# A change to a kernel

A Trainium2 kernel in raw Bass. Each change is traced through the code before it is run; then its result is given, and at the end why.

## The inputs

From the reference program:

~~~python
D_MODEL = 1024
BATCH = 1
SEQ = 256
DEPTH = 2
SC_WIDTH = D_MODEL // 2
SC_KERNEL = 3
MLA_HEADS = 8
MLA_NOPE = 64
MLA_ROPE = 32
MLA_V = 64
MLA_Q_RANK = 384
MLA_KV_RANK = 256
ROPE_BASE = 10000.0
Q_BLOCK = 128
IN_COLS = 3 * SC_WIDTH + MLA_Q_RANK + MLA_KV_RANK + MLA_ROPE
MIX_WIDTH = SC_WIDTH + MLA_HEADS * MLA_V
CONF_KERNEL = 31
CONF_WIDTH = D_MODEL
D_FF = 4 * D_MODEL
N_EVEN = (DEPTH + 1) // 2
N_ODD = DEPTH // 2
EPS = 1e-6
DEPTH_2 = 1
HEAD_DIM = 64
ROPE_THETA = 10000.0
NORM_EPS = 1e-6
NEG_INF = -1e30
DIFF_HEADS = 4
DIFF_V_DIM = 2 * HEAD_DIM
DIFF_WIDTH = DIFF_HEADS * DIFF_V_DIM
NSA_HEADS = 8
NSA_KV_GROUPS = 2
NSA_HEADS_PER_GROUP = NSA_HEADS // NSA_KV_GROUPS
NSA_WIDTH = NSA_HEADS * HEAD_DIM
KV_COLS = NSA_KV_GROUPS * HEAD_DIM
CMP_BLOCK = 32
CMP_STRIDE = 16
CMP_HIDDEN = 4 * HEAD_DIM
SLC_BLOCK = 64
SLC_TOPK = 16
WINDOW = 512
NSA_Q_BLOCK = 64
N_BRANCHES = 3
MIX_WIDTH_2 = DIFF_WIDTH + NSA_WIDTH
_drawn_inputs = setup_inputs
def setup_inputs(seed=0):
    out = dict(first_inputs(seed))
    for name, value in second_inputs(seed + 1).items():
        if name != "x":
            out[name + "_2"] = value
    return out
def setup_inputs(seed=0):
    import zlib
    import numpy as np
    out = dict(_drawn_inputs(seed))
    spreads = {}
    factors = {'even_q_norm': 8.0,
     'even_kv_norm': 7.534,
     'odd_b_pw1': 3.904,
     'odd_ln_b': 4.138,
     'lambda_q1_2': 200.0,
     'lambda_q2_2': 8.0,
     'lambda_k2_2': 8.0,
     'diff_subln_2': 3.244,
     'k_cmp_pos_2': 64.0,
     'v_cmp_pos_2': 4.585,
     'ffn_post_norm_2': 3.014,
     'lambda_k1_2': 8.0,
     'k_cmp_w1_2': 5.223,
     'k_cmp_w2_2': 5.025}
    for name, (base, spread) in spreads.items():
        noise = np.random.default_rng([zlib.crc32(name.encode()), seed]).standard_normal(out[name].shape)
        drawn = base * np.exp(spread * noise) if base else spread * noise
        out[name] = jnp.asarray(drawn.astype(out[name].dtype))
    for name, factor in factors.items():
        out[name] = (out[name] * factor).astype(out[name].dtype)
    return out
~~~

## The kernel

This version passes the check below. Parts that the changes do not touch are left out, as marked.

~~~python
from contextlib import ExitStack
import numpy as np
import concourse.bass as bass
from concourse import mybir
F32 = mybir.dt.float32
F32R = mybir.dt.float32r
BF16 = mybir.dt.bfloat16
I32 = mybir.dt.int32
ALU = mybir.AluOpType
ACT = mybir.ActivationFunctionType
AX = mybir.AxisListType.X
ds = bass.ds
P = 128
T = 256
M = T // P
D = 1024
KD = D // P
# ... lines 18 to 24 left out
MLP_BLOCKS = 4096 // 512
TAPS = 31
CONV_PAD = TAPS // 2
FFT = 128
# ... lines 29 to 32 left out
HD = 64
# ... lines 34 to 52 left out
def shape_constants():
# ... lines 54 to 74 left out
    half = np.arange(1, FFT // 2)
# ... lines 76 to 84 left out
    both = np.arange(FFT) < FFT - 2
    for i, (first, end) in enumerate(SPANS):
# ... lines 87 to 105 left out
FIRST = {}
_n = 0
for _name, _count in STAGES:
    FIRST[_name] = _n
# ... lines 110 to 113 left out
class Steps:
    def __init__(self, eng, sem):
        self.eng, self.sem, self.count, self.turn, self.per = eng, sem, 0, None, 0
    def link(self, ins):
        self.count += 1
        ins.then_inc(self.sem, 1)
        self.eng.wait_ge(self.sem, self.count if self.turn is None else self.turn * self.per + self.count)
    def enter(self, turn, per):
        self.turn, self.per, self.at = turn, per, self.count
# ... lines 123 to 125 left out
        self.turn = None
def two_blocks(nc, a, out):
    with ExitStack() as ctx:
# ... lines 129 to 131 left out
        def S(name):
            if name not in sems:
                sems[name] = ctx.enter_context(nc.semaphore(name))
            return sems[name]
# ... lines 136 to 139 left out
        act_hl = sb("act_hl", [P, KD, 2 * T], F32R)
        hl2 = sb("hl2", [P, 5, 2 * T], F32R)
        nrm = sb("nrm", [P, M, D])
# ... lines 143 to 146 left out
        st = sb("st", [P, 192])
# ... lines 148 to 167 left out
        qT, kT1 = nrm[:, :, :].rearrange("p m (h t) -> p (m h) t", h=4), AR(2048, NH, T)
# ... lines 169 to 180 left out
        taps_w = AR(4864, D, p=TAPS)
        rawb = AR(5888, 2048)
        sel_raw = AR(7936, 2, P)
        pq = AR(8192, 2, D)
# ... lines 185 to 189 left out
        zb = AR(0, 8, T)
        eb = AR(7152, 8, T)
# ... lines 192 to 204 left out
        t1, t2 = nrm[:, 0, :], nrm[:, 1, :]
        kcv = hl2[:, :, :].rearrange("p a b -> p (a b)")[:, 0:1088].rearrange("p (a i w) -> p a i w", a=2, i=2)
        vsel = nrm[:, 1, 0:512].rearrange("p (h d) -> p h d", h=8)
        pcT = nrm[:, 1, 512:768]
        pcm = nrm[:, 1, 768:1024].rearrange("p (m h n) -> p m h n", m=2, h=8)
        pc = nrm[:, 0, 0:256].rearrange("p (a h m n) -> p a h m n", a=2, h=4, m=2)
        hidrep = nrm[:, 0, 256:512].rearrange("p (c h n) -> p c h n", c=2, h=8)
        hid_kv = nrm[:, 0, 512:632]
        hidc, hidv = (hid_kv[:, 60 * i:60 * i + 60].rearrange("p (c n) -> p c n", c=2) for i in range(2))
        hid_th = nrm[:, 0, 640:760]
        hpre = nrm[0:67, 1, 512:1024].rearrange("p (a n) -> p a n", a=2)
        kcT = nrm[:, 0, 896:926]
# ... lines 217 to 224 left out
        ssh = st[:, 144:148]
        ssx = st[:, 160:164]
        rs_post, rs_pre = st[:, 150:152], st[:, 152:154]
        eps_next = st[:, 168:170]
        SCALE_LATER = (1, 3)
        junk = AR(0, M, D)
        one_row = AR(2048, P, p=1)
        ss = st[:, 0:2]
        rstd = st[:, 2:4]
        mhalf = st[:, 4:12]
        ss4, rs4 = st[:, 12:16], st[:, 16:20]
        mv = st[:, 20:24].rearrange("p (m c) -> p m c", m=2)
        bns = st[:, 24:48].rearrange("p (m h c) -> p m h c", m=2, h=2)
        ss8, rs8 = st[:, 48:56], st[:, 56:64]
        nmx = [st[:, 72 + 4 * i:76 + 4 * i] for i in range(2)]
# ... lines 240 to 245 stand in the diff
        crs = st[:, 128:144]
        VC = {}
        r = 0
        for name, n in (("ln_g", 8), ("ln_b", 8), ("sc", 12), ("kpos", 16), ("vpos", 16)):
            VC[name] = r
            r += n
        VROWS = r
        def vcol(name, i, n=1):
            return col[:, 0, VC[name] + i:VC[name] + i + n]
        ps = ctx.enter_context(nc.psum_tensor("ps", [P, 8, 512], F32))
        ACC, UP = 0, 4
        TURN_BANK = (ACC, ACC, ACC, ACC, UP, ACC)
        PW_BANKS = ((4, 5), (1, 3), (4, 5), (4, 5))
        SPEC = 6
        def tall_out(bank, m, width=1024):
            return ps[:, bank + 2 * m:bank + 2 * m + 2, :].rearrange("p b n -> p (b n)")[:, 0:width]
        def turned(bank, k0, n):
            v = ps[:, bank:bank + 4, :].rearrange("p b (h t) -> p (b h) t", h=2)
# ... lines 264 to 269 stand in the diff
            return turned_tile(bank, m, k0 // 4)[:, k0 % 4:k0 % 4 + n, :]
        def score_bank(u):
            return UP if u < DH else ACC + 2 - 2 * (u % 2)
        def kcv_of(par, part):
            return kcv[64 * par:64 * par + 64, :, part, 0:256]
        def turned_windows(par):
            return ps[64 * par:64 * par + 64, ACC + 2:ACC + 4, :].rearrange("p a (i q) -> p a i q", q=2)[:, :, :, par]
# ... lines 277 to 283 left out
        pw2 = view_k(a["odd_w_pw2"][0])
# ... lines 285 to 294 left out
        for j, (k, n) in enumerate(TALL_K):
            piece[FIRST["w_in_tall"] + j] = (n, A_COLS, [w_in[:, k:k + n, 3 * SCW:3 * SCW + A_COLS]])
        UQ_K = [(0, 2), (2, 1)]
        for j, (k, n) in enumerate(UQ_K):
            piece[FIRST["w_uq"] + j] = (n, NH * QKD, [w_uq[:, k:k + n, :]])
        piece[FIRST["w_ukv"]] = (2, 1024, [w_ukv])
        for name, w in (("w_out", w_out), ("pw2", pw2), ("w_out_2", w_out_2)):
# ... lines 302 to 308 left out
        for c, (n0, n) in enumerate(W2C):
            for j in range(4):
                k0, kn, c0, cn = (4 * (j % 2), 4, n0 + 512 * (j // 2), 512) if c == 2 else (2 * j, 2, n0, n)
                piece[FIRST["w_in_2"] + 4 * c + j] = (kn, cn, [w_in_2[:, k0:k0 + kn, c0:c0 + cn]])
# ... lines 313 to 333 left out
        with nc.Block() as block:
            @block.sync
            def _(sp):
                def load(n):
# ... lines 338 to 341 left out
                    for i, src in enumerate(srcs):
# ... lines 343 to 384 left out
                def load_in_loop(n, i, per, src, cols=None):
                    slot = n % RING if per == 4 else (n - FIRST["ffn"]) % FF_RING
                    sp.wait_ge(S("w_split"), i * per + (n - (RING if per == 4 else FF_RING) + 1))
# ... lines 388 to 433 left out
                def gate_up(n, i, turn):
                    for h in range(2):
                        for g, w in enumerate((w_gate, w_up)):
# ... lines 437 to 452 left out
            def _(gp):
                me = Steps(gp, S("pool_step"))
                cursor = [0]
                def hi(n):
# ... lines 457 to 460 left out
                    gp.tensor_scalar(w_hi[slot_of(n)][:, 0:w], raw[slot_of(n)][:, 0:w], 1.0, 0.0,
                                     ALU.mult, ALU.add).then_inc(S("w_hi"), 1)
# ... lines 463 to 466 left out
                def hi_in_loop(n, turn, per):
                    each = landed_at(n + per) - landed_at(n)
                    gp.wait_ge(S(f"landed{slot_of(n)}"), turn * each + landed_at(n))
                    gp.wait_ge(S("pe_piece"), turn * per + (n - back(n) + 1))
                    gp.sem_inc(S("pool_turn"), 1)
                    gp.tensor_scalar(w_hi[slot_of(n)][:, :], raw[slot_of(n)][:, :], 1.0, 0.0,
                                     ALU.mult, ALU.add).then_inc(S("w_hi"), 1)
                def rsqrt(dst, src, parts, sem):
                    for c0, c1, scale in parts:
                        me.link(gp.tensor_scalar(src[:, c0:c1], src[:, c0:c1], scale, EPS, ALU.mult, ALU.add))
# ... lines 477 to 483 left out
                def row_rsqrt(dst, sums, m, eps=EPS):
# ... lines 485 to 487 left out
                    me.link(gp.tensor_scalar(h, h, sums[:, 2 * m + 1:2 * m + 2], eps, ALU.add, ALU.add))
                    gp.tensor_tensor(dst[:, m:m + 1], h, mhalf[:, 0:1], ALU.pow).then_inc(S("rstd"), 1)
                def next_eps(m):
# ... lines 491 to 493 left out
                    me.link(gp.tensor_scalar(h, h, ssx[:, 2 * m + 1:2 * m + 2], EPS, ALU.add, ALU.add))
# ... lines 495 to 497 left out
                def bias_low(i, dst):
                    gp.wait_ge(S("bias_hi"), i + 1)
                    gp.wait_ge(S("w_hi"), cursor[0])
                    gp.tensor_tensor(dst[64:P, :], rawb[64:P, 1024 * i:1024 * i + 1024], dst[64:P, :].bitcast(F32),
                                     ALU.subtract).then_inc(S("bias_lo"), 1)
                    gp.wait_ge(S("bias_lo"), i + 1)
                def boundary(s, last):
                    hi_until(last + 1)
                    if s == 2:
# ... lines 507 to 513 stand in the diff
                        row_rsqrt(rs_pre, ssx, 0)
                    gp.wait_ge(S("normed"), all_normed - 2)
                    if s == 4:
                        hi_until(last + 3)
                        row_rsqrt(rs_post, ssh, 1, eps[1])
                        hi_until(last + 4)
                        row_rsqrt(rs_pre, ssx, 1)
                    else:
                        hi_until(last + 2)
# ... lines 523 to 527 left out
                        cursor[0] = min(last + 4, FIRST["ffn"] + 2) + 1
                        gp.wait_ge(S("w_hi"), cursor[0])
                def first_rsqrt(m):
# ... lines 531 to 533 left out
                    me.link(gp.tensor_scalar(h, h, ssx[:, 2 * m + 1:2 * m + 2], EPS, ALU.add, ALU.add))
                    gp.tensor_tensor(rs_pre[:, m:m + 1], h, mhalf[:, 0:1], ALU.pow).then_inc(S("rstd"), 1)
# ... lines 536 to 555 left out
                hi_until(FIRST["pw2"] + 3)
                for m in range(M):
                    gp.wait_ge(S("ln_stats"), m + 1)
                    me.link(gp.tensor_scalar(ss[:, m:m + 1], mv[:, m, 1:2], EPS, None, ALU.add))
                    gp.tensor_tensor(rstd[:, m:m + 1], ss[:, m:m + 1], mhalf[:, 0:1], ALU.pow)\
                        .then_inc(S("ln_rstd"), 1)
# ... lines 562 to 569 left out
                with gp.Fori(0, FF_BLOCKS - 2) as i:
                    for j in range(3):
# ... lines 572 to 577 left out
                        gp.tensor_scalar(w_hi[slot_of(q)][:, :], raw[slot_of(q)][:, :], 1.0, 0.0,
                                         ALU.mult, ALU.add).then_inc(S("w_hi"), 1)
# ... lines 580 to 584 left out
            def _(dve):
                me = Steps(dve, S("dve_step"))
                link = me.link
                tt, stt, tsc = dve.tensor_tensor, dve.scalar_tensor_tensor, dve.tensor_scalar
                cursor = [0]
                def lo(n, turn=0, per=0):
                    w = width_of(n)
                    dve.wait_ge(S("w_hi"), turn * per + n + 1)
                    tt(w_lo[slot_of(n)][:, 0:w], raw[slot_of(n)][:, 0:w],
                       w_hi[slot_of(n)][:, 0:w].bitcast(F32), ALU.subtract).then_inc(S("w_split"), 1)
# ... lines 595 to 610 left out
                def piece_done(n, turn=0, per=0):
                    dve.wait_ge(S("pe_piece"), turn * per + n + 1)
                def act_lo(src, k0, n, count, scale=1.0):
                    dve.wait_ge(S("act_hi"), count)
                    dst, high = act_hl[:, k0:k0 + n, T:2 * T], act_hl[:, k0:k0 + n, 0:T].bitcast(F32)
                    if scale == 1.0:
                        tt(dst, src, high, ALU.subtract).then_inc(S("act_lo"), 1)
                    else:
                        stt(dst, src, scale, high, ALU.mult, ALU.subtract).then_inc(S("act_lo"), 1)
                norms, rsts, outs, ssqs = [0], [0], [0], [0]
                his = [0]
                def next_rstd():
                    rsts[0] += 1
                    dve.wait_ge(S("rstd"), rsts[0])
                half = (slice(0, 512), slice(512, D))
# ... lines 626 to 644 left out
                def pre_tile(m, g):
# ... lines 646 to 649 left out
                    for h in half:
                        stt(nrm[:, m, h], x[:, m, h], rs_pre[:, m:m + 1], gain[g % 4][:, h], ALU.mult, ALU.mult)\
                            .then_inc(S("normed"), 1)
                def post_add_pre(s, m, g):
# ... lines 654 to 657 left out
                    for i, h in enumerate(half):
# ... lines 659 to 661 left out
                        stt(nrm[:, m, h], x[:, m, h], rs_pre[:, m:m + 1], gain[g % 4][:, h], ALU.mult, ALU.mult)\
                            .then_inc(S("normed"), 1)
                def low_tile(m, bank):
                    n = TILE_STEP[m]
                    for k0 in range(0, KD, n):
                        his[0] += 1
                        dve.wait_ge(S("act_hi"), his[0])
                        k = slice(k0, k0 + n)
                        tt(act_hl[:, k, T + m * P:T + (m + 1) * P], turned_part(bank, m, k0, n),
                           act_hl[:, k, m * P:(m + 1) * P].bitcast(F32), ALU.subtract).then_inc(S("act_lo"), 1)
# ... lines 672 to 701 left out
                def rope(dst, src, cos, sin, ta, tb, half):
                    idx = (slice(None),) * (len(dst.shape) - 1)
                    first, second = idx + (slice(0, half),), idx + (slice(half, 2 * half),)
# ... lines 705 to 712 left out
                def first_norm(m):
                    next_rstd()
                    for i, h in enumerate(half):
                        dve.wait_ge(S("gain_row"), i + 1)
                        stt(nrm[:, m, h], x[:, m, h], rs_pre[:, m:m + 1], ps[:, ACC + 2 + i, :], ALU.mult, ALU.mult)\
                            .then_inc(S("normed"), 1)
# ... lines 719 to 728 left out
                dve.wait_ge(S("cols"), 1)
# ... lines 730 to 737 left out
                for i, quarter in enumerate((0.25, 0.0)):
                    turns = rt[:, 2 + i:3 + i, 0:32].rearrange("p o (m f) -> p (o m) f", m=2)
# ... lines 740 to 746 left out
                    tsc(red, red, -3.1415925, None, ALU.max).then_inc(S("angles"), 1)
# ... lines 748 to 783 left out
                for i, (k, n) in enumerate(((0, 2), (2, 2), (4, 1))):
                    dve.wait_ge(S("lat_hi"), i + 1)
                    tt(hl2[:, k:k + n, T:2 * T], turned(ACC, k, n), hl2[:, k:k + n, 0:T].bitcast(F32),
                       ALU.subtract).then_inc(S("lat_lo"), 1)
# ... lines 788 to 859 left out
                act_lo(gate_b[:, 2:4, :], 2, 2, his[0])
# ... lines 861 to 864 left out
                def mlp(n0, s):
                    blocks = MLP_BLOCKS * s
                    def square(i):
                        for j in range(2):
                            dve.wait_ge(S("half_copied"), 6 + 2 * blocks + 2 * i + j + 1)
                            c = slice(2 * j, 2 * j + 2)
                            link(tt(htmp[:, c, :], ps[:, UP + 2 * j:UP + 2 * j + 2, 0:T], htmp[:, c, :], ALU.add))
                            stt(hb[:, c, :], htmp[:, c, :], 0.0, htmp[:, c, :], ALU.max, ALU.mult)\
                                .then_inc(S("hidden"), 1)
                    def hidden_lo(i, dst=hl2):
                        for j in range(2):
                            dve.wait_ge(S("hid_hi"), 2 * blocks + 2 * i + j + 1)
                            c = slice(2 * j, 2 * j + 2)
                            tt(dst[:, c, T:2 * T], hb[:, c, :], dst[:, c, 0:T].bitcast(F32), ALU.subtract)\
# ... lines 879 to 894 left out
                    hidden_lo(MLP_BLOCKS - 1, act_hl)
# ... lines 896 to 898 left out
                def gated(b):
                    for m in range(M):
                        dve.wait_ge(S("gate_tanh"), 2 * b + m + 1)
                        stt(nrm[:, m, T * b:T * b + T], eg[:, m, :], 1.0, ps[:, PW_BANKS[b][m], 0:T], ALU.add, ALU.mult)\
                            .then_inc(S("u"), 1)
                def filtered(b):
                    for i, blks in enumerate((slice(0, 2), slice(2, 3))):
# ... lines 906 to 921 left out
                for b in range(4):
                    gated(b)
                    lo_until(n + 2 * b + 4)
                    filtered(b)
                    lo_until(n + 2 * b + 5)
                row_stats(0, 0)
                row_stats(1, 0)
# ... lines 929 to 946 stand in the diff
                    v = cst[:, c + 64 * m:c + 64 * m + 64]
                    for _ in shape:
                        v = v.unsqueeze(1)
                    return v.to_broadcast([P, *shape, 64])
                n = FIRST["w_in_2"]
                lo_until(n + 6)
                piece_done(n + 3)
                kd = tok2.rearrange("p (m a g u d) -> p m a g u d", m=2, a=4, g=2, u=2)
                for m in range(M):
                    src = tall_out(ACC, m, 768).rearrange("p (a v g d) -> p a v g d", a=3, v=2, g=2)[:, :, 0]
                    ta, tb = (t[:, 0:384].rearrange("p (a g d) -> p a g d", a=3, g=2) for t in (t1, t2))
                    link(rope(kd[:, m, 0:3, :, 0, :], src, tab(C_COS, m, 3, 2), tab(C_SIN, m, 3, 2), ta, tb, HD // 2))
                    link(tt(kd[:, m, 0:3, :, 1, :], ta, tb, ALU.add))
# ... lines 960 to 962 left out
                link(tsc(gates[:, :, :], gates[:, :, :], 1.0, 0.5, ALU.add, ALU.mult))
                lo_until(n + 9)
                dve.wait_ge(S("kcv_hi"), 1)
                for par in range(2):
                    ins = tt(kcv_of(par, 1), turned_windows(par), kcv_of(par, 0).bitcast(F32), ALU.subtract)
                tt(kcv[:, :, 1, 256:272], pos_cols, kcv[:, :, 0, 256:272].bitcast(F32), ALU.subtract)\
# ... lines 969 to 977 left out
                rope_heads(tall_out(UP, 0), 0, 16, dqk[:, 0])
                rope_heads(tall_out(UP, 1), 1, 16, dqk[:, 1])
                dve.sem_inc(S("roped"), 1)
                lo_until(n + 13)
                def rope_queries_2(m):
# ... lines 983 to 986 left out
                    link(tt(nqt[m][:, :, 2, :], ta[:, :, 0, :], tb[:, :, 0, :], ALU.add))
                    dve.sem_inc(S("nq_roped"), 1)
                def compressed_hidden():
                    dve.wait_ge(S("hid_tanh"), 1)
                    link(stt(hid_kv, hid_th, 1.0, ps[:, ACC + 1, 0:120], ALU.add, ALU.mult))
# ... lines 992 to 997 left out
                pcv = nrm[:, 0, 0:256].rearrange("p (r n) -> p r n", n=16)[:, :, 0:15]
# ... lines 999 to 1006 left out
                def weigh(u):
# ... lines 1008 to 1012 left out
                    if u < DH:
                        link(stt(cf[b][:, 0:2], rsum[b].rearrange("p (m a) -> p m a", m=2)[:, :, 0], lamn[:, :],
                                 rinv[u % 4].rearrange("p (m a) -> p m a", m=2)[:, :, 1], ALU.mult, ALU.mult))
                        for m, c in enumerate((slice(0, 128), slice(128, 384))):
                            ins = stt(p2[b][:, 0, c], p2[b][:, 1, c], cf[b][:, m:m + 1], p2[b][:, 0, c],
                                      ALU.mult, ALU.add)
# ... lines 1019 to 1028 left out
                def compressed_kv():
                    dve.wait_ge(S("cmp_kv"), 1)
                    tsc(kcT, ps[:, ACC + 1, 128:158], 0.5, None, ALU.mult).then_inc(S("kcT"), 1)
# ... lines 1032 to 1034 left out
                def compressed_shift():
# ... lines 1036 to 1044 left out
                    tt(pcv, pcv, cmx.unsqueeze(2).to_broadcast([P, 16, 15]), ALU.subtract).then_inc(S("cshift"), 1)
# ... lines 1046 to 1095 left out
                for j in range(2):
                    his[0] += 1
                    dve.wait_ge(S("act_hi"), his[0])
                    stt(act_hl[:, 2 * j:2 * j + 2, T:2 * T], turned(ACC + 2, 2 * j, 2), subln,
                        act_hl[:, 2 * j:2 * j + 2, 0:T].bitcast(F32), ALU.mult, ALU.subtract).then_inc(S("act_lo"), 1)
# ... lines 1101 to 1142 left out
            def _(act):
# ... lines 1144 to 1152 left out
                his = [0]
                def piece_done(n, turn=0, per=0):
                    act.wait_ge(S("pe_piece"), turn * per + n + 1)
                def act_high(src, k0, n, scale=1.0):
                    f(act_hl[:, k0:k0 + n, 0:T], src, ACT.Copy, scale=scale).then_inc(S("act_hi"), 1)
                turns, outs = [0], [0]
# ... lines 1159 to 1180 left out
                def high_tile(m, bank):
                    n = TILE_STEP[m]
                    for k0 in range(0, KD, n):
                        turns[0] += 1
                        act.wait_ge(S("turned"), turns[0])
# ... lines 1186 to 1206 left out
                def high_of_turned(bank, pairs):
                    for j in range(pairs):
                        turns[0] += 1
                        act.wait_ge(S("turned"), turns[0])
# ... lines 1211 to 1244 left out
                for i, (k, n) in enumerate(((0, 2), (2, 2), (4, 1))):
                    act.wait_ge(S("lat_turned"), i + 1)
                    f(hl2[:, k:k + n, 0:T], turned(ACC, k, n), ACT.Copy).then_inc(S("lat_hi"), 1)
# ... lines 1248 to 1260 left out
                def queries_copied(j):
                    act.wait_ge(S("q_turned"), j + 1)
                    f(qT[0:QKD, 2 * j:2 * j + 2, :], ps[0:QKD, ACC + j, :].rearrange("p (h t) -> p h t", h=2),
                      ACT.Copy, scale=float(QKD) ** -0.5).then_inc(S("qT"), 1)
                for j in range(3):
                    queries_copied(j)
                def pair_out(h, sem, bank, k0):
# ... lines 1268 to 1275 left out
                def head_exp(h):
# ... lines 1277 to 1280 left out
                    for m in range(M):
                        ins = f(prob[h % 3][:, m, :], ps[:, b, m * T:(m + 1) * T], ACT.Exp, bias=nmx[b][:, m:m + 1],
# ... lines 1283 to 1287 left out
                act_high(gate_b, 0, 4)
# ... lines 1289 to 1311 left out
                def mlp(n0, s):
# ... lines 1313 to 1335 left out
                    hidden_hi(MLP_BLOCKS - 1, None, act_hl)
# ... lines 1337 to 1349 left out
                for b in range(4):
                    piece_done(FIRST["pw1"] + 2 * b + 1)
                    for m in range(M):
                        if b:
                            act.wait_ge(S("u"), 2 * b - 1 + m)
                        f(eg[:, m, :], ps[:, PW_BANKS[b][m], T:2 * T], ACT.Tanh, scale=0.5).then_inc(S("gate_tanh"), 1)
                    if b == 0:
                        filter_out(1)
# ... lines 1358 to 1377 stand in the diff
                hi(n + 4)
                hi(n + 5)
                hi(n + 6)
                act.wait_ge(S("roped"), 1)
                for m in range(M):
                    src = tall_out(ACC, m)[:, 0:792]
                    f(vsw[:, m, :, :], src[:, 256:768].rearrange("p (a v n) -> p a v n", a=2, v=2)[:, :, 1, :], ACT.Copy)
                    f(gates[:, m, :], src[:, 768:792], ACT.Tanh, scale=0.5)
# ... lines 1386 to 1406 left out
                for j in range(4):
                    act.wait_ge(S("dqk_turned"), j + 1)
                    f(dqkT[:, 2 * j:2 * j + 2, :], ps[:, UP + j, :].rearrange("p (h t) -> p h t", h=2), ACT.Copy,
                      scale=HD ** -0.5 if j < 2 else 1.0).then_inc(S("dqkT"), 1)
# ... lines 1411 to 1414 left out
                def queries_turned(swap):
                    for j in range(2):
                        act.wait_ge(S("nq_turned"), 2 * swap + j + 1)
                        f((nqT, nqT_swap)[swap][:, 2 * j:2 * j + 2, :], ps[:, ACC + 2 + j, :].rearrange("p (h t) -> p h t", h=2), ACT.Copy,
                          scale=HD ** -0.5).then_inc(S("nqT"), 1)
                def diff_out(u):
                    act.wait_ge(S("att_out"), u + 1)
                    scale = [rinv[u % 4][:, 2 * m:2 * m + 1] for m in range(M)]
                    for m in range(M):
                        f(od[:, 2 * u + m, :], ps[:, UP + 3, m * P:(m + 1) * P], ACT.Copy, scale=scale[m])
                    for m in range(M):
                        ins = f(od_junk[:, m, :], ps[:, UP + 3, m * P:(m + 1) * P], ACT.Square, scale=scale[m],
# ... lines 1427 to 1429 left out
                def exponentials(u):
# ... lines 1431 to 1434 left out
                    for m, c in enumerate((slice(0, 128), slice(128, 384))):
                        for j in range(2):
                            k = 2 * m + j
                            ins = f(p2[b][:, j, c], ps[:, bank + j, c], ACT.Exp, bias=nmx[b][:, k:k + 1],
# ... lines 1439 to 1462 left out
                f(hid_th, ps[:, ACC + 1, 0:120], ACT.Tanh, scale=0.5).then_inc(S("hid_tanh"), 1)
# ... lines 1464 to 1483 left out
                for j in range(2):
                    turns[0] += 1
                    act.wait_ge(S("turned"), turns[0])
                    act_high(turned(ACC + 2, 2 * j, 2), 2 * j, 2, subln)
# ... lines 1488 to 1497 left out
                def gate_half(i, turn):
# ... lines 1499 to 1510 left out
                    f(esum, gsum, ACT.Tanh, scale=0.5).then_inc(S("ff_tanh"), 1)
                def ff_hi(i, dst=hl2):
                    act.wait_ge(S("ff_hidden"), i + 1)
                    f(dst[:, 0:2, 0:T], hb[:, 0:2, :], ACT.Copy, scale=0.5).then_inc(S("ff_hi"), 1)
# ... lines 1515 to 1521 left out
                ff_hi(FF_BLOCKS - 1, act_hl)
# ... lines 1523 to 1526 left out
            def _(pe):
                def mm(o, l, r, start, stop):
                    return pe.matmul(o, l, r, start=start, stop=stop, skip_group_check=True)
                def turn(o, src):
                    return pe.transpose(o, src, ident[0:src.shape[0], 0:src.shape[0]])
# ... lines 1532 to 1534 left out
                def arrived(n, turn_=0, per=0):
                    pe.wait_ge(S("w_split"), turn_ * per + n + 1)
# ... lines 1537 to 1540 left out
                def wide(n, bank, lhs_k0, moving, first, last, k, cols, turn_=0, per=0, read=None, out=False):
                    wh = w_hi[slot_of(n)][:, 0:k * cols].rearrange("p (k n) -> p k n", k=k)
                    wl = w_lo[slot_of(n)][:, 0:k * cols].rearrange("p (k n) -> p k n", k=k)
                    width = moving.shape[2]
                    for c0 in range(0, cols // P, 2):
                        if read:
                            pe.wait_ge(S(read[0]), read[1 + c0 // 2])
                        for part in range(2):
                            if c0 == 0:
                                pe.wait_ge(S("w_hi" if part == 0 else "w_split"), turn_ * per + n + 1)
                            for c in (c0, c0 + 1):
                                s = slice(c * P, (c + 1) * P)
                                for kk in range(k):
                                    act_k = moving[:, lhs_k0 + kk, :]
                                    if part == 0:
                                        mm(ps[:, bank + c, 0:width], wh[:, kk, s], act_k, first and kk == 0, False)
                                    else:
                                        ins = mm(ps[:, bank + c, 0:width // 2], wl[:, kk, s], act_k[:, 0:width // 2],
                                                 False, last and kk == k - 1)
# ... lines 1560 to 1566 stand in the diff
                        arrived(n, turn_, per)
                    wh = w_hi[slot_of(n)][:, 0:k * cols].rearrange("p (k n) -> p k n", k=k)
                    wl = w_lo[slot_of(n)][:, 0:k * cols].rearrange("p (k n) -> p k n", k=k)
                    for parts in ((0, 2), (1,)) if low_last else ((0, 1, 2),):
# ... lines 1571 to 1576 stand in the diff
                                for part in parts:
                                    lt, w = ((h, wh), (h, wl), (l, wh))[part]
                                    for j, c0 in enumerate(range(0, cols, split)):
                                        if half is not None and j != half:
                                            continue
                                        c1 = min(cols, c0 + split)
                                        ins = mm(ps[:, bank + apart * m + j, 0:c1 - c0], lt, w[:, kk, c0:c1],
                                                 first and kk == 0 and part == 0, last and kk == k - 1 and part == 2)
                    if free:
                        ins.then_inc(S("pe_piece"), 1)
                    return ins
                def tall_by_tile(n, lhs, first=False, waits=None, turn_bank=None):
                    for j, (src, k0) in enumerate(lhs):
                        if waits and waits[j]:
                            pe.wait_ge(S(waits[j][0]), waits[j][1])
                        ins = tall(n + j, ACC, src, k0, first and j == 0, j == len(lhs) - 1, 2, 1024, tiles=(0,), free=False)
                    ins.then_inc(S("tile_out"), 1)
                    for h in range(2):
                        for j, (src, k0) in enumerate(lhs):
                            if h == 1 and j == len(lhs) - 1 and turn_bank is not None:
                                turn_m(turn_bank, 0)
                            ins = tall(n + j, ACC, src, k0, first and j == 0, j == len(lhs) - 1, 2, 1024, tiles=(1,),
                                       free=h == 1, half=h)
                        if h == 0:
                            ins.then_inc(S("half_out"), 1)
                normed, lows = [0], [0]
                def turn_m(bank, m):
                    for k in range(KD):
                        if k % 4 == 0:
                            normed[0] += 1
                            pe.wait_ge(S("normed"), normed[0])
                        ins = turn(turned_tile(bank, m, k // 4)[:, k % 4, :], nrm[:, m, k * P:(k + 1) * P])
                        if (k + 1) % TILE_STEP[m] == 0:
                            ins.then_inc(S("turned"), 1)
                def tile_lows(m, k):
                    need_lows(lows[0] + sum(KD // n for n in TILE_STEP[:m]) + k // TILE_STEP[m] + 1)
                def wide_by_tile(n, turn_bank, between=None, out=False, turn_late=True):
                    def by_tile(v, m):
                        return v.rearrange("p (a t) -> p a t", a=2)[:, :, m * P:(m + 1) * P]
                    def low_part(piece_, toks, cs):
                        h, wl = piece_ - n, pv_hl(w_lo, piece_)
                        for c in cs:
                            for kk in range(4):
                                ins = mm(ps[:, UP + c, toks], wl[:, kk, c * P:(c + 1) * P],
                                         act_hl[:, 4 * h + kk, toks], False, h == 1 and kk == 3)
                        return ins
                    for m in range(M):
                        if m == 1 and turn_late:
                            turn_m(turn_bank, 1)
                            keep_warm(turn_bank, 4)
                        for h in range(2):
                            pe.wait_ge(S("w_hi"), n + h + 1)
                            wh = pv_hl(w_hi, n + h)
                            for kk in range(4):
                                tile_lows(m, 4 * h + kk)
                                for c in range(4):
                                    ins = mm(by_tile(ps[:, UP + c, :], m), wh[:, kk, c * P:(c + 1) * P],
                                             by_tile(act_hl[:, 4 * h + kk, :], m), m == 0 and h == 0 and kk == 0, False)
                        if m == 0:
                            if not turn_late:
                                turn_m(turn_bank, 1)
                            arrived(n)
                            low_part(n, slice(0, P), range(4))
                    if between:
                        between()
                    arrived(n + 1)
                    for c in range(4):
                        low_part(n, slice(P, T), (c,))
                        ins = low_part(n + 1, slice(0, T), (c,))
                        if c == 3:
# ... lines 1647 to 1662 stand in the diff
                keep_warm(UP + 3, 10)
                pe.wait_ge(S("one_row"), 1)
                pe.wait_ge(S("gain0"), 16)
                for h in range(2):
                    mm(ps[:, ACC + 2 + h, :], one_row, gain[0][0:1, 512 * h:512 * h + 512], True, True)\
                        .then_inc(S("gain_row"), 1)
                keep_warm(UP + 3, 6)
# ... lines 1670 to 1672 left out
                def turn_rows():
                    pe.wait_ge(S("rows_in"), 16 * 5)
                    turn(ps[:, ACC + 3, 0:VROWS], rows[0:VROWS, 0, :]).then_inc(S("cols"), 1)
                wide_by_tile(W_IN_WIDE[0], ACC, turn_rows, turn_late=False)
                lows[0] += TILE_LOWS
                pe.wait_ge(S("cols_read"), 1)
                for j, (k, kn) in enumerate(TALL_K):
                    tall(FIRST["w_in_tall"] + j, ACC, act_hl, k, j == 0, j == 2, kn, A_COLS, split=QR)
                for b in (1, 2):
                    for h in range(2):
                        wide(W_IN_WIDE[b] + h, UP, 4 * h, act_hl, h == 0, h == 1, 4, 512,
                             read=("wide_read", 2 * b - 1, 2 * b) if h == 0 else None)
                    if b == 1:
                        pe.wait_ge(S("kpe"), 1)
                        for i, (k, kn) in enumerate(((0, 2), (2, 2), (4, 1))):
                            for kk in range(k, k + kn):
                                for m in range(M):
                                    pe.wait_ge(S("lat_normed"), m + 1)
                                    ins = turn(turned(ACC, kk, 1)[:, 0, m * P:(m + 1) * P],
                                               lat[:, m, kk * P:(kk + 1) * P])
                            ins.then_inc(S("lat_turned"), 1)
                for j, (k, kn) in enumerate(UQ_K):
                    if j == 0:
                        pe.wait_ge(S("lat_lo"), 3)
                    tall(FIRST["w_uq"] + j, ACC, hl2, k, j == 0, j == 1, kn, NH * QKD)
                pe.wait_ge(S("wide_read"), 6)
                tall(FIRST["w_ukv"], UP, hl2, 3, True, True, 2, 1024)
# ... lines 1700 to 1776 left out
                tall_by_tile(FIRST["w_out"] + 1, [(act_hl, 2), (act_hl, 4), (act_hl, 6)],
                             waits=[("act_lo", lows[0] + 4), None, ("act_lo", lows[0] + 6)], turn_bank=TURN_BANK[1])
                lows[0] += 6
                def mlp(n0, s):
# ... lines 1781 to 1783 left out
                    def up(n, i, per, turn_=None):
                        free = ("hidden", 2 * blocks + 2 * i + 1, 2 * blocks + 2 * i + 2)
# ... lines 1786 to 1798 left out
                    last = MLP_BLOCKS - 1
# ... lines 1800 to 1803 left out
                    tall_by_tile(n0 + 4 * last + 1, [(hl2, 2), (act_hl, 0), (act_hl, 2)],
                                 waits=[None, ("hid_lo", done + 1), ("hid_lo", done + 2)],
                                 turn_bank=TURN_BANK[2 * s + 2])
# ... lines 1807 to 1810 left out
                def pw_part(n, h, m, bank, parts, by_lows=False):
                    wh, wl = pv_hl(w_hi, n), pv_hl(w_lo, n)
                    for kk in range(4):
# ... lines 1814 to 1817 left out
                        for lt, w in [((high, wh), (low, wh), (high, wl))[i] for i in parts]:
                            ins = mm(ps[:, bank, :], lt, w[:, kk, :], False, h == 1 and kk == 3)
# ... lines 1820 to 1830 left out
                def forward(b):
# ... lines 1832 to 1836 left out
                    for blk in range(BLOCKS):
                        if blk == MIDDLE:
                            pe.wait_ge(S("u_mid"), 2 * b + 2)
                        src = u_mid if blk == MIDDLE else nrm[:, blk, T * b:T * b + T]
# ... lines 1841 to 1844 left out
                def inverse(b):
# ... lines 1846 to 1855 left out
                    for j in range(2):
                        for m, half in enumerate((slice(64, P), slice(0, 64))):
                            ins = mm(ps[half, ACC + 2 * m + q, at:at + T], inv_t[:, 2 * MIDDLE + j, half],
# ... lines 1859 to 1880 left out
                lows[0] += TILE_LOWS
                pe.wait_ge(S("pq_out"), 1)
                filter_of(1)
                for b in range(4):
# ... lines 1885 to 1887 left out
                        if b == 1:
                            pe.wait_ge(S("u"), 2)
                        pw_bias(b + 1)
                        pw(b + 1, 0)
                    forward(b)
                    if b < 3:
                        pw(b + 1, 1)
# ... lines 1895 to 1909 stand in the diff
                    if m == 1:
                        turn_m(UP, 1)
                        keep_warm(UP, 4)
                    for j in range(4):
                        tile_lows(m, 2 * j + 1)
                        if m == 0 and j == 3:
                            keep_warm(UP + 3, 9)
                        tall(n + j, ACC, act_hl, 2 * j, j == 0, j == 3, 2, 792, tiles=(m,), free=m == 1)
                lows[0] += TILE_LOWS
                kd = tok2.rearrange("p (m a n) -> p m a n", m=2, a=8)
                for q in range(4):
                    if q == 3:
                        pe.wait_ge(S("roped"), 1)
                        pe.wait_ge(S("gate_e"), 1)
                        for j, kind in enumerate((1, 2, 0, 3)):
# ... lines 1925 to 1928 left out
                    tall(n + 4 + q, UP, act_hl, 2 * q, q == 0, q == 3, 2, 1024)
                pe.wait_ge(S("kT2"), 2)
                for h in range(2):
                    tall(n + 8 + h, ACC, act_hl, 4 * h, h == 0, h == 1, 4, 512, apart=1)
# ... lines 1933 to 1939 left out
                def query_block(h):
                    if h == 0:
                        pe.wait_ge(S("kcv_lo"), 1)
                    tall(FIRST["w_in_2"] + 10 + h, ACC + 2, act_hl, 4 * h, h == 0, h == 1, 4, 512, apart=1)
                def compress(q):
# ... lines 1945 to 1949 left out
                    for kk in range(8):
                        at = 8 * h + kk
                        win = kcv[:, a_].rearrange("p i w -> p (i w)")[:, at:at + 529:8]
                        c = slice(256 * a_, 256 * a_ + 256)
                        mm(ps[0:67, ACC, c], win, piece_of(w_hi, n)[:, kk, :], at == 0, False)
                        ins = mm(ps[0:33, ACC, c], win[:, 0:33], piece_of(w_lo, n)[:, kk, :], False, at == 15)
# ... lines 1956 to 1976 left out
                def causal_scores(bank, pairs):
                    for m, (c0, w) in enumerate(spans):
                        for j, (q, key) in enumerate(pairs):
# ... lines 1980 to 2120 left out
                for h in range(DH):
                    for m in range(M):
                        ins = turn(turned(ACC + 2, h, 1)[:, 0, m * P:(m + 1) * P], od[:, 2 * h + m, :])
                    if h % 2:
                        ins.then_inc(S("turned"), 1)
# ... lines 2126 to 2132 left out
                tall_by_tile(FIRST["w_out_2"] + 1, [(act_hl, 2), (act_hl, 4), (act_hl, 6)],
                             waits=[None, None, ("act_lo", lows[0])], turn_bank=TURN_BANK[5])
                f0 = FIRST["ffn"]
                def gate_up(n, i, per):
                    free = ("ff_sum", 2 * i + 1, 2 * i + 2)
# ... lines 2138 to 2175 left out
~~~

## The check

Each version is built for the chip and then run in the instruction-level simulator with its race detector on. The run must end, and the outputs must be finite and agree with the reference within bounds. A version can fail by a data race, a semaphore race, a deadlock, NaN or inf, wrong values, a read of memory that it has not written, or a refusal by the build. The simulator fills memory that was never written with NaN and refuses most reads of bytes that still belong to an earlier tile.

## Change 1, to the kernel above

~~~diff
--- before.py
+++ after.py
@@ -240,6 +240,8 @@
         rsum = [st[:, 80 + 4 * i:84 + 4 * i] for i in range(2)]
         rinv = [st[:, at:at + 4] for at in (88, 92, 64, 68)]
         subln = st[:, 172:173]
+        ln_shift = st[:, 173:174]
+        Z_GROUPS = ((0, 1), (1, 1), (2, 2), (4, 2), (6, 2))
         cf = [st[:, 96 + 4 * i:100 + 4 * i] for i in range(2)]
         lam4 = st[:, 106:110]
         cmx = st[:, 112:128]
@@ -264,6 +266,8 @@
             return v[:, k0:k0 + n, :]
         TILE_STEP = (4, 4)
         TILE_LOWS = sum(KD // n for n in TILE_STEP)
+        def z_bank(k):
+            return ps[:, UP + k % 4, T * (k // 4):T * (k // 4) + T]
         def turned_tile(bank, m, j):
             return ps[:, bank + 2 * m + j, :].rearrange("p (k t) -> p k t", k=4)
         def turned_part(bank, m, k0, n):
@@ -507,7 +511,7 @@
                         bias_low(0, bias_pw1)
                     eps = [eps_next[:, m:m + 1] if s - 1 in SCALE_LATER else EPS for m in range(M)]
                     row_rsqrt(rs_post, ssh, 0, eps[0])
-                    all_normed = 4 + 4 * s + (4 if s >= 3 else 0)
+                    all_normed = 4 + 4 * s + (2 if s >= 3 else 0)
                     if s in SCALE_LATER:
                         next_eps(0)
                     else:
@@ -929,18 +933,40 @@
                 for m in range(M):
                     row_stats(m, 1)
                     dve.bn_aggr(mv[:, m, :], bns[:, m, :, :]).then_inc(S("ln_stats"), 1)
-                for h in half:
-                    for m in range(M):
-                        dve.wait_ge(S("ln_rstd"), m + 1)
-                        tsc(nrm[:, m, h], tall_out(ACC, m)[:, h], mv[:, m, 0:1], rstd[:, m:m + 1], ALU.subtract, ALU.mult)\
-                            .then_inc(S("normed"), 1)
+                for i, h in enumerate(half):
+                    dve.wait_ge(S("ln_rstd"), i + 1)
+                    if i == 1:
+                        tsc(ln_shift, mv[:, 1, 0:1], rstd[:, 1:2], -1.0, ALU.mult, ALU.mult).then_inc(S("ln_shift"), 1)
+                    tsc(nrm[:, 0, h], tall_out(ACC, 0)[:, h], mv[:, 0, 0:1], rstd[:, 0:1], ALU.subtract, ALU.mult)\
+                        .then_inc(S("normed"), 1)
+                def z_odd(k):
+                    dve.wait_ge(S("z_turned"), k + 1)
+                    tsc(zb[:, k, :], z_bank(k), vcol("ln_g", k), vcol("ln_b", k), ALU.mult, ALU.add)\
+                        .then_inc(S("z_odd"), 1)
+                def silu(g):
+                    k0, kn = Z_GROUPS[g]
+                    dve.wait_ge(S("z_tanh"), g + 1)
+                    stt(zb[:, k0:k0 + kn, :], eb[:, k0:k0 + kn, :], 1.0, zb[:, k0:k0 + kn, :], ALU.add, ALU.mult)\
+                        .then_inc(S("silu"), 1)
+                def z_low(g):
+                    k0, kn = Z_GROUPS[g]
+                    his[0] += 1
+                    act_lo(zb[:, k0:k0 + kn, :], k0, kn, his[0], 0.5)
+                z_odd(1)
+                z_odd(3)
+                silu(0)
+                silu(1)
+                z_low(0)
+                silu(2)
+                z_low(1)
+                z_odd(5)
+                z_low(2)
+                silu(3)
+                z_odd(7)
+                z_low(3)
+                silu(4)
+                z_low(4)
                 lo_until(FIRST["pw2"] + 3)
-                for j in range(4):
-                    dve.wait_ge(S("z_tanh"), j + 1)
-                    c = slice(2 * j, 2 * j + 2)
-                    stt(zb[:, c, :], eb[:, c, :], 1.0, zb[:, c, :], ALU.add, ALU.mult).then_inc(S("silu"), 1)
-                    his[0] += 1
-                    act_lo(zb[:, c, :], 2 * j, 2, his[0], 0.5)
                 boundary(3, FIRST["mlp1"] - 1)
                 mlp(FIRST["mlp1"], 1)
                 def tab(c, m, *shape):
@@ -1358,20 +1384,37 @@
                     for m, half in enumerate((slice(64, P), slice(0, 64))):
                         act.wait_ge(S("u"), 2 * b + m + 1)
                         f(u_mid[half, :], nrm[half, m, T * b:T * b + T], ACT.Copy).then_inc(S("u_mid"), 1)
-                def silu_high(j):
-                    act.wait_ge(S("silu"), j + 1)
-                    act_high(zb[:, 2 * j:2 * j + 2, :], 2 * j, 2, 0.5)
-                for k in range(KD):
-                    act.wait_ge(S("turned"), turns[0] + k // 2 + 1)
-                    f(zb[:, k, :], turned(UP, k, 1)[:, 0, :], ACT.Identity, bias=vcol("ln_b", k), scale=vcol("ln_g", k))\
+                for i, h in enumerate((slice(0, 512), slice(512, D))):
+                    act.wait_ge(S("ln_shift"), 1)
+                    f(nrm[:, 1, h], tall_out(ACC, 1)[:, h], ACT.Identity, bias=ln_shift, scale=rstd[:, 1:2])\
+                        .then_inc(S("normed_1"), 1)
+                def z_even(k):
+                    act.wait_ge(S("z_turned"), k + 1)
+                    f(zb[:, k, :], z_bank(k), ACT.Identity, bias=vcol("ln_b", k), scale=vcol("ln_g", k))\
                         .then_inc(S("z"), 1)
-                    if k % 2:
-                        if k > 1:
-                            silu_high(k // 2 - 1)
-                        act.wait_ge(S("z"), k + 1)
-                        f(eb[:, k - 1:k + 1, :], zb[:, k - 1:k + 1, :], ACT.Tanh, scale=0.5).then_inc(S("z_tanh"), 1)
-                silu_high(3)
-                turns[0] += 4
+                def z_tanh(g):
+                    k0, kn = Z_GROUPS[g]
+                    act.wait_ge(S("z"), (k0 + kn - 1) // 2 + 1)
+                    act.wait_ge(S("z_odd"), (k0 + kn) // 2)
+                    f(eb[:, k0:k0 + kn, :], zb[:, k0:k0 + kn, :], ACT.Tanh, scale=0.5).then_inc(S("z_tanh"), 1)
+                def z_high(g):
+                    k0, kn = Z_GROUPS[g]
+                    act.wait_ge(S("silu"), g + 1)
+                    act_high(zb[:, k0:k0 + kn, :], k0, kn, 0.5)
+                z_even(0)
+                z_tanh(0)
+                z_even(2)
+                z_tanh(1)
+                z_high(0)
+                z_tanh(2)
+                z_high(1)
+                z_even(4)
+                z_high(2)
+                z_tanh(3)
+                z_even(6)
+                z_high(3)
+                z_tanh(4)
+                z_high(4)
                 boundary(3, FIRST["mlp1"] - 1)
                 mlp(FIRST["mlp1"], 1)
                 n = FIRST["w_in_2"]
@@ -1560,7 +1603,7 @@
                         if out and c0 == 0:
                             ins.then_inc(S("front_out"), 1)
                     ins.then_inc(S("pe_piece"), 1)
-                def tall(n, bank, lhs, lhs_k0, first, last, k, cols, turn_=0, per=0, tiles=range(M), free=True, half=None, apart=2, split=512, low_last=False):
+                def tall(n, bank, lhs, lhs_k0, first, last, k, cols, turn_=0, per=0, tiles=range(M), free=True, half=None, apart=2, split=512, low_last=False, k_waits=None):
                     if low_last:
                         pe.wait_ge(S("w_hi"), n + 1)
                     else:
@@ -1571,6 +1614,8 @@
                         if parts == (1,):
                             arrived(n, turn_, per)
                         for kk in range(k):
+                            if k_waits:
+                                need_lows(k_waits[kk])
                             for m in tiles:
                                 h = lhs[:, lhs_k0 + kk, m * P:(m + 1) * P]
                                 l = lhs[:, lhs_k0 + kk, T + m * P:T + (m + 1) * P]
@@ -1647,16 +1692,20 @@
                             ins.then_inc(S("pe_piece"), 2)
                         if out and c == 1:
                             ins.then_inc(S("front_out"), 1)
-                def turn_normed(bank=ACC):
+                def turn_normed():
                     for k in range(KD):
                         for m in range(M):
                             if k == 0:
                                 keep_warm(SPEC + 1, 10 if m == 0 else 4)
-                            pe.wait_ge(S("normed"), normed[0] + 2 * (k // 4) + m + 1)
-                            ins = turn(turned(bank, k, 1)[:, 0, m * P:(m + 1) * P], nrm[:, m, k * P:(k + 1) * P])
-                        if k % 2:
-                            ins.then_inc(S("turned"), 1)
-                    normed[0] += 4
+                            if m == 0:
+                                pe.wait_ge(S("normed"), normed[0] + k // 4 + 1)
+                            else:
+                                pe.wait_ge(S("normed_1"), k // 4 + 1)
+                            if m == 0 and k >= 4:
+                                pe.wait_ge(S("z_odd" if k % 2 else "z"), k // 2 - 1)
+                            ins = turn(z_bank(k)[:, m * P:(m + 1) * P], nrm[:, m, k * P:(k + 1) * P])
+                        ins.then_inc(S("z_turned"), 1)
+                    normed[0] += 2
                 def need_lows(n):
                     pe.wait_ge(S("act_lo"), n)
                 pe.wait_ge(S("blank"), 1)
@@ -1895,15 +1944,14 @@
                     if b:
                         inverse(b - 1)
                 inverse(3)
-                turn_normed(UP)
+                turn_normed()
                 for m in range(M):
                     for h in range(2):
                         mm(ps[:, ACC + 2 * m + h, :], sel[:, h, :], bias_pw2, True, False)
-                need_lows(lows[0] + 1)
-                tall(FIRST["pw2"], ACC, act_hl, 0, False, False, 2, 1024)
+                tall(FIRST["pw2"], ACC, act_hl, 0, False, False, 2, 1024, k_waits=(lows[0] + 1, lows[0] + 2))
                 tall_by_tile(FIRST["pw2"] + 1, [(act_hl, 2), (act_hl, 4), (act_hl, 6)],
-                             waits=[("act_lo", lows[0] + j) for j in (2, 3, 4)], turn_bank=TURN_BANK[3])
-                lows[0] += 4
+                             waits=[("act_lo", lows[0] + j) for j in (3, 4, 5)], turn_bank=TURN_BANK[3])
+                lows[0] += 5
                 mlp(FIRST["mlp1"], 1)
                 n = FIRST["w_in_2"]
                 for m in range(M):
~~~

### Trace

1. Hunks in order:
 - `st` column 173 becomes `ln_shift`, and `Z_GROUPS` is added.
 - `z_bank(k)` is a 256-column half of bank 4+k%4.
 - Pool's `all_normed` adds 2, not 4, from s=3.
 - DVE normalises tile 0 only, makes `ln_shift`, and runs `z_odd`, `silu` and `z_low` in five groups. `lo_until(pw2+3)` moves behind them.
 - ACT normalises tile 1 (`normed_1`) and runs `z_even`, `z_tanh` and `z_high`. `turns[0] += 4` goes.
 - `tall` gains `k_waits`.
 - `turn_normed` uses `z_bank`, `z_turned` and new waits.
 - The pw2 calls use five lows.

2. `ln_shift` shape and value. `tsc(ln_shift, mv[:, 1, 0:1], rstd[:, 1:2], -1.0, mult, mult)` gives -mean*rstd in [P,1], one pointer scalar and one immediate, which is legal for DVE. ACT computes rstd*x - mean*rstd, equal to (x-mean)*rstd. Column 173 touches neither `subln` (172) nor `eps_next` (168:170) and lies inside 192. Owners in left-out lines cannot be seen.

3. Does ACT see complete operands? ACT waits `ln_shift` 1. DVE issued that instruction after `ln_rstd` 2, so Pool's rstd[1] has landed, and `mv` had landed at `ln_stats` 2. That chain orders both ACT reads.

4. Can ACT overwrite `nrm[:, 1]` while u is still read? PE's `forward(3)` precedes `inverse(3)`, whose output DVE's `row_stats` reads before `ln_stats`. The Trainium skill says matmuls complete in program order, so forward's reads are over. ACT's own `u_mid` copies are over too: PE's `forward(3)` waits for `u_mid` 8, and the same chain leads back to ACT's wait on `ln_shift`. DVE reads ACC banks 0,1 while ACT reads 2,3, so no bank is shared. DVE's statistics reads of banks 2,3 are behind `ln_stats`.

5. `normed` counts. First norm gives 4, boundaries 1 and 2 give 8, LN now gives 2, boundary 3 gives 4, total 18. `all_normed` at s=3 is 4+12+2=18, and the wait for 16 is tile 0 of boundary 3. At s=4 the total is 22, at s=5 it is 26. On PE, `normed[0]` is 12 entering `turn_normed`. k=0..3 waits 13, k=4..7 waits 14, then 14 is kept. The next `turn_m` waits 15. All agree.

6. `normed_1` is raised by ACT twice, and waited at 1 for k<4 and 2 for k>=4. Each half covers columns 0..511 or 512..1023, matching k*128. ACT needs nothing from PE in between.

7. PSUM halves. k=0..3 go to banks 4,5,6,7 columns 0:256, and k=4..7 to the same banks columns 256:512. Could PE write a bank while it is read? k=4 waits z>=1 (`z_even(0)`, bank 4). k=5 waits z_odd>=1 (`z_odd(1)`, bank 5). k=6 waits z>=2 (bank 6). k=7 waits z_odd>=2 (`z_odd(3)`, bank 7). Even banks are read by ACT only and odd ones by DVE only, so the readers never meet. `keep_warm` into bank 7 happens only at k=0, before `z_odd(3)` can have its turn. Transposes overwrite, and the other half is consumed, so cleared bits harm nothing.

8. `z_turned` rises once per k on the m=1 transpose, and m=0 completes earlier. `z_even(k)` and `z_odd(k)` wait k+1. `turned` is no longer raised here, and ACT's `turns` no longer advances by 4, so later `turned` waits stay aligned.

9. `z_tanh` waits:
 - g0: z 1, z_odd 0. g1: z 1, z_odd 1.
 - g2: z 2, z_odd 2. g3: z 3, z_odd 3. g4: z 4, z_odd 4.
 These cover blocks 0; 1; 2,3; 4,5; 6,7. A wait for zero is met at once. Each semaphore has one incrementing engine.

10. Does the two-queue order cycle? ACT runs e0, t0, e2, t1, h0, t2, h1, e4, h2, t3, e6, h3, t4, h4. DVE runs o1, o3, s0, s1, l0, s2, l1, o5, l2, s3, o7, l3, s4, l4. h0 needs s0, which needs t0. s2 needs t2, behind h0, met. l1 needs h1, which needs s1, already issued. l2 needs h2, which needs s2. t3 needs o5, placed before l2. s3 needs t3. h3 needs s3. t4 needs o7, which is before l3. s4 needs t4. No back edge appears. PE's k=4..7 need only e0, o1, e2, o3, so e4, o5, e6, o7 are fed.

11. In-place `zb`. `z_odd` writes are complete before the tanh covering them, and `silu` waits that tanh, so the same-engine read after write is guarded. `z_low` waits `act_hi`, which follows `silu` completion. The 0.5 factors in `act_high` and the `stt` path give z*(1+tanh(z/2))/2.

12. DVE now writes `zb` odd rows. Could ACT or PE still use AR(0..2047)? The first write follows `z_turned` 2, hence PE's k=1, hence `normed_1` 1, behind every earlier ACT instruction in its FIFO. `eb` keeps its writer. `vcol` pointers are fp32 in SBUF; `col` is filled on the column path, far earlier. `z_bank` is DVE's single PSUM tensor input.

13. Lows. DVE raises `act_lo` five times and ACT raises `act_hi` five; `his[0]` adds five. PE waits +1 for k=0, +2 for k=1, then +3 (k 2,3), +4 and +5, and adds 5. With `lows[0]` at base B, block 3 tiles then wait from B+6, matching the stream.

14. Bias matmuls overwrite ACC banks after PE's waits of `normed` 14 and `normed_1` 2, so both readers are finished. Next UP writes in mlp follow `act_lo` B+5, behind `z_even(6)` and `z_odd(7)`.

15. Moving `lo_until(pw2+3)`. No z instruction depends on PE's pw2 tall, whose `arrived` waits for these splits. Pool gives `ln_rstd` before entering boundary 3, and its hi of pw2+3 comes before `ln_rstd`. No cycle forms. Ring constants are left out.

16. Four new semaphores are asked for; the total cannot be formed. Left-out absolute waits on `z`, `normed` or `act_lo` are unseen. The riskiest new access is ACT's write of `nrm[:, 1]` from ACC banks 2,3, closed by `act.wait_ge(S("ln_shift"), 1)`. All printed counts balance, so the forecast is that the version passes.

Verdict before the run: it passes the check (chance of passing: 84 in 100).

### Result

The version passed the check.

## Why change 1 passed

A near version failed with a data race:

~~~text
PsumBankConflict: PSUM bank conflict (core 0): Activation READ(ps) and the earlier PE WRITE(ps) both use PSUM bank 4, partitions 0-31, and nothing orders them: the earlier instruction is PE instruction #1883 and engine Activation is only synchronized with PE instructions through #1881.
Prior Instruction I-4441 :  PE Matmult wait:S[normed_1]>=1 out=[dt.float32@ps_set+2432:[[4096, 128], [1, 128]]] in=[dt.float32@cst_set:[[632, 128], [1, 128]], dt.float32@nrm_set+1152:[[2048, 128], [1, 128]]] start_tensor_calc=True stop_tensor_calc=True is_transpose=True tile_size=(128, 128) tile_position=(0, 0)  update:S[z_turned]++1
[cut]
~~~

From that version to this one:

~~~diff
--- before.py
+++ after.py
@@ -267,4 +267,6 @@
         TILE_STEP = (4, 4)
         TILE_LOWS = sum(KD // n for n in TILE_STEP)
+        def z_bank(k):
+            return ps[:, UP + k % 4, T * (k // 4):T * (k // 4) + T]
         def turned_tile(bank, m, j):
             return ps[:, bank + 2 * m + j, :].rearrange("p (k t) -> p k t", k=4)
@@ -940,5 +942,5 @@
                 def z_odd(k):
                     dve.wait_ge(S("z_turned"), k + 1)
-                    tsc(zb[:, k, :], turned(UP, k, 1)[:, 0, :], vcol("ln_g", k), vcol("ln_b", k), ALU.mult, ALU.add)\
+                    tsc(zb[:, k, :], z_bank(k), vcol("ln_g", k), vcol("ln_b", k), ALU.mult, ALU.add)\
                         .then_inc(S("z_odd"), 1)
                 def silu(g):
@@ -1389,5 +1391,5 @@
                 def z_even(k):
                     act.wait_ge(S("z_turned"), k + 1)
-                    f(zb[:, k, :], turned(UP, k, 1)[:, 0, :], ACT.Identity, bias=vcol("ln_b", k), scale=vcol("ln_g", k))\
+                    f(zb[:, k, :], z_bank(k), ACT.Identity, bias=vcol("ln_b", k), scale=vcol("ln_g", k))\
                         .then_inc(S("z"), 1)
                 def z_tanh(g):
@@ -1691,5 +1693,5 @@
                         if out and c == 1:
                             ins.then_inc(S("front_out"), 1)
-                def turn_normed(bank=ACC):
+                def turn_normed():
                     for k in range(KD):
                         for m in range(M):
@@ -1700,5 +1702,7 @@
                             else:
                                 pe.wait_ge(S("normed_1"), k // 4 + 1)
-                            ins = turn(turned(bank, k, 1)[:, 0, m * P:(m + 1) * P], nrm[:, m, k * P:(k + 1) * P])
+                            if m == 0 and k >= 4:
+                                pe.wait_ge(S("z_odd" if k % 2 else "z"), k // 2 - 1)
+                            ins = turn(z_bank(k)[:, m * P:(m + 1) * P], nrm[:, m, k * P:(k + 1) * P])
                         ins.then_inc(S("z_turned"), 1)
                     normed[0] += 2
@@ -1941,5 +1945,5 @@
                         inverse(b - 1)
                 inverse(3)
-                turn_normed(UP)
+                turn_normed()
                 for m in range(M):
                     for h in range(2):
~~~

The most fragile place is the PSUM traffic around the eight transposed blocks. PE keeps transposing while Activation and DVE already read finished blocks. In the near version block k went to `turned(UP, k, 1)`, so blocks 0 and 1 shared bank 4. `z_even(0)` waits only for `z_turned` 1, while PE goes straight on to block 1.

The message prints that PE write at offset 2432 = 2048 + 384: bank 4, columns 384 to 511, which is block 1, tile 1. The Activation read is likely `z_even(0)`, as the message does not print it in full.

In the passing version `UP + k % 4` spreads blocks 0 to 3 over banks 4 to 7. Bank 4 is used again only at k=4, behind `pe.wait_ge(S("z_odd" if k % 2 else "z"), k // 2 - 1)`. That gives `z` 1 for k=4, `z_odd` 1 for k=5, `z` 2 for k=6 and `z_odd` 2 for k=7: exactly the earlier reader of each bank. Even k lie in banks 4 and 6 for Activation, odd k in 5 and 7 for DVE, so the two readers never share a bank.

The rule comes from the message and from the Trainium skill's PSUM page: two engines must not touch one bank and quadrant unordered, even at disjoint columns.

The trace in hindsight. The forecast was right. Step 7 decided it: it maps blocks to banks, recounts the four reuse waits correctly and separates the readers by parity. It does not spell out that blocks 0 and 1 no longer share a bank, though its bank list shows it. Step 16 ranks the write of `nrm[:, 1]` as the riskiest access, whereas the near version's run broke in the banks of step 7. The pass settles, for the simulator, the doubts left on unseen lines: other owners of `st` column 173 (step 2), ring constants (step 15), and the semaphore total and absolute waits (step 16). The near version's harm on a chip is not run.

To carry over. When a change lets readers start on single transposed blocks instead of pairs, map every block to its PSUM bank. Check that the next PE write goes to another bank, or waits for the read of the block that held that bank, even where the columns differ.
